# A change to a kernel

A Trainium2 kernel in raw Bass. Each change is traced through the code before it is run; then its result is given, and at the end why.

## The inputs

From the reference program:

~~~python
D_MODEL = 1024
BATCH = 1
SEQ = 1024
DEPTH = 1
DEC_BATCH = 1
DEC_SEQ = 32
PAST_LEN = 256
CHUNK = 64
EPS = 1e-6
NEG_INF = -1e30
MLA_HEADS = 8
QK_NOPE = 64
QK_ROPE = 32
V_DIM = 64
Q_RANK = 384
KV_RANK = 256
MLA_WIDTH = MLA_HEADS * V_DIM
ROPE_THETA = 10000.0
Q_BLOCK = 128
CONV_WIDTH = 512
CONV_K = 3
D_MIX = MLA_WIDTH + CONV_WIDTH
SPLITS = (Q_RANK, Q_RANK + KV_RANK, Q_RANK + KV_RANK + QK_ROPE,
          Q_RANK + KV_RANK + QK_ROPE + CONV_WIDTH,
          Q_RANK + KV_RANK + QK_ROPE + 2 * CONV_WIDTH)
D_IN = Q_RANK + KV_RANK + QK_ROPE + 3 * CONV_WIDTH
PEER_HEADS = 8
N_KEYS = 128
N_EXPERTS = N_KEYS * N_KEYS
PEER_TOPK = 16
PEER_DQ = 256
PEER_BLOCK = 128
kernel_name = "hymba_mla_shortconv_peer_stream_step"
_drawn_inputs = setup_inputs
def setup_inputs(seed: int = 0) -> dict:
    key = jax.random.key(seed)
    ks = jax.random.split(key, 24)
    nrm = lambda k, shape, s: jax.random.normal(k, shape, jnp.float32) * s
    gain = lambda k, shape: 1.0 + 0.02 * jax.random.normal(k, shape, jnp.float32)
    return {
        "x_prompt": nrm(ks[0], (BATCH, SEQ, D_MODEL), 1.0),
        "x_sample": nrm(ks[1], (DEC_BATCH, DEC_SEQ, D_MODEL), 1.0),
        "cache_kv_latent": nrm(ks[2], (DEPTH, DEC_BATCH, PAST_LEN, KV_RANK), 1.0),
        "cache_k_rope": nrm(ks[3], (DEPTH, DEC_BATCH, PAST_LEN, QK_ROPE), 1.0),
        "state_conv": nrm(ks[4], (DEPTH, DEC_BATCH, CONV_K - 1, CONV_WIDTH), 1.0),
        "g_attn_norm": gain(ks[5], (DEPTH, D_MODEL)),
        "w_in": nrm(ks[6], (DEPTH, D_MODEL, D_IN), D_MODEL ** -0.5),
        "g_q": gain(ks[7], (DEPTH, Q_RANK)),
        "w_uq": nrm(ks[8], (DEPTH, Q_RANK, MLA_HEADS * (QK_NOPE + QK_ROPE)), Q_RANK ** -0.5),
        "g_kv": gain(ks[9], (DEPTH, KV_RANK)),
        "w_ukv": nrm(ks[10], (DEPTH, KV_RANK, MLA_HEADS * (QK_NOPE + V_DIM)), KV_RANK ** -0.5),
        "w_conv": nrm(ks[11], (DEPTH, CONV_K, CONV_WIDTH), CONV_K ** -0.5),
        "g_mla_out": gain(ks[12], (DEPTH, MLA_WIDTH)),
        "g_conv_out": gain(ks[13], (DEPTH, CONV_WIDTH)),
        "w_out": nrm(ks[14], (DEPTH, D_MIX, D_MODEL), D_MIX ** -0.5),
        "g_ffn_norm": gain(ks[15], (DEPTH, D_MODEL)),
        "w_peer_q": nrm(ks[16], (DEPTH, D_MODEL, PEER_HEADS * PEER_DQ), D_MODEL ** -0.5),
        "peer_keys": nrm(ks[17], (DEPTH, PEER_HEADS, 2, N_KEYS, PEER_DQ // 2), (PEER_DQ // 2) ** -0.5),
        "peer_u": nrm(ks[18], (DEPTH, N_EXPERTS, D_MODEL), D_MODEL ** -0.5),
        "peer_v": nrm(ks[19], (DEPTH, N_EXPERTS, D_MODEL), PEER_HEADS ** -0.5),
        "g_final": gain(ks[20], (D_MODEL,)),
    }
def setup_inputs(seed=0):
    import zlib
    import numpy as np
    out = dict(_drawn_inputs(seed))
    spreads = {}
    factors = {'g_q': 3.389,
     'g_mla_out': 10.538,
     'g_conv_out': 9.952,
     'g_ffn_norm': 10.153,
     'g_final': 8.727}
    for name, (base, spread) in spreads.items():
        noise = np.random.default_rng([zlib.crc32(name.encode()), seed]).standard_normal(out[name].shape)
        drawn = base * np.exp(spread * noise) if base else spread * noise
        out[name] = __import__('jax').numpy.asarray(drawn.astype(out[name].dtype))
    for name, factor in factors.items():
        out[name] = (out[name] * factor).astype(out[name].dtype)
    return out
~~~

## The kernel

This version passes the check below. Parts that the changes do not touch are left out, as marked.

~~~python
from contextlib import ExitStack
import numpy as np
import concourse.bass as bass
from concourse import mybir
F32 = mybir.dt.float32
U32 = mybir.dt.uint32
ALU = mybir.AluOpType
ACT = mybir.ActivationFunctionType
AX = mybir.AxisListType
P = 128
D = 1024
KC = D // P
SEQ, DEC, PAST = 1024, 32, 256
TILES = SEQ // P
S_TILE = TILES
# ... lines 16 to 19 left out
H, NOPE, ROPE, VD = 8, 64, 32, 64
QK = NOPE + ROPE
HALF = ROPE // 2
SCALE = float(QK) ** -0.5
QR, KVR, CW, CK = 384, 256, 512, 3
QC, CC = QR // P, CW // P
NATW = QR + KVR + ROPE
NKEYS, TOPK, PH = 128, 16, 8
NEXP = NKEYS * NKEYS
SLOTS = PH * TOPK
KEYS = SEQ
KB = KEYS // P
NAT_BLOCKS = 6
IN_BLOCKS = NAT_BLOCKS + 3 * CC
PQ_BLOCKS = 2 * PH
BLOCKS = IN_BLOCKS + PQ_BLOCKS
WBUF = 2
RING = 4
# ... lines 38 to 45 stand in the diff
NCOLS = 39
def first(t):
    return isinstance(t, int) and t == 0
def sample(t):
    return isinstance(t, int) and t == S_TILE
# ... lines 51 to 55 left out
    def link(self, eng, ins, wait=None):
# ... lines 57 to 61 left out
def build(nc, a):
    with ExitStack() as ctx:
# ... lines 64 to 71 left out
        w_ukv = sb("w_ukv_sb", 2 * H * (NOPE + VD))
        keysT = sb("keysT_sb", PQ_BLOCKS * NKEYS)
# ... lines 74 to 85 left out
        idx_front = sb("idx_front", SLOTS, U32)
        idx_peer = sb("idx_peer", SLOTS, U32)
        idx_lead = sb("idx_lead", LEAD, U32)
        gate_front = sb("gate_front", SLOTS)
        gate_peer = sb("gate_peer", SLOTS)
        rope = sb("rope", ROPE)
        actT = sb("actT", KC * P)
        ckn = sb("ckn", KVR + ROPE)
        qT = sb("qT", H * P)
        cqT = qT[:, 0:QR]
        ckT = qT[:, QR:QR + KVR]
        uT = sb("uT", CC * (P + CK - 1))
        convT = sb("convT", CW)
        attn = convT
        convp = sb("convp", CC * (CK - 1))
# ... lines 101 to 104 left out
        ident = sb("ident", P)
        fold = sb("fold", DEC)
        ones = sb("ones", 1)
        bufA = sb("bufA", D)
        bufB = sb("bufB", D)
        diag = sb("diag", 2 * P)
        rtmp = bufA[:, D - 4 * H * HALF:D]
        tv = sb("tv", PQ_BLOCKS * TOPK)
        ti = sb("ti", PQ_BLOCKS * TOPK, U32)
        tif = sb("tif", 2 * TOPK)
        best = sb("best", SLOTS)
# ... lines 116 to 121 left out
        dots = sb("dots", SLOTS)
        gl = sb("gl", SLOTS)
        wk = sb("wk", SLOTS)
# ... lines 125 to 129 left out
        acc = ctx.enter_context(nc.psum_tensor("acc", [P, 2 * 512], F32))
# ... lines 131 to 134 left out
        def wait_apart(eng, s, value):
            eng.wait_ge(s, value)
            eng.sem_inc(s_passed["pool" if eng is nc.gpsimd else "dve"], 1)
# ... lines 138 to 159 left out
        s_ckn = sem("s_ckn")
        s_cqps = sem("s_cq_turned")
        s_cqT = sem("s_cqT")
# ... lines 163 to 166 left out
        s_kv = sem("s_kv_kept")
        s_qps = sem("s_q_ps")
        s_qn = sem("s_qn")
        s_qr = sem("s_q_rotated")
        s_qTps = sem("s_q_turned")
        s_qT = sem("s_qT")
# ... lines 173 to 222 left out
        act_p = Count(sem("s_act_peer"), 2 * SLOTS)
# ... lines 224 to 226 left out
        w_ukv_v = w_ukv[:, :].rearrange("p (k h c) -> p k h c", k=2, h=H)
        keysT_v = keysT[:, :].rearrange("p (b n) -> p b n", b=PQ_BLOCKS)
        wst_v = [w[:, :].rearrange("p (k n) -> p k n", k=KC) for w in wst]
        kT_v = kT[:, :].rearrange("p (h k) -> p h k", h=H)
        actT_v = actT[:, :].rearrange("p (k n) -> p k n", k=KC)
        uT_v = uT[:, :].rearrange("p (j n) -> p j n", j=CC)
# ... lines 233 to 239 stand in the diff
        pqT = bufB[:, 0:2 * P]
        s2 = bufA[:, 0:128]
        cand = bufA[:, 128:384]
        cand2 = bufA[:, 384:640]
        hot = bufA[:, 640:896].rearrange("p (k c) -> p k c", c=TOPK)
        Sb = [S0, S1]
        Tb = [T0, T1]
        Mb = [M0, M1]
# ... lines 248 to 252 left out
        def v3(ap, n):
            return ap.rearrange("p (k n) -> p k n", k=n)
        block = ctx.enter_context(nc.Block())
        @block.sync
        def _(sp):
            def load_block(t, b):
                if b >= WBUF or not isinstance(t, int) or t > 0:
                    sp.wait_ge(s_wused, BLOCKS * t + b - WBUF + 1)
                if b == NAT_BLOCKS - 1:
                    sp.dma_start(wst_v[b % WBUF][:, :, 0:ROPE],
                                 a["w_nar"].rearrange("p (k n) -> p k n", k=KC)).then_inc(s_w[b % WBUF], 16)
                else:
                    sp.dma_start(wst[b % WBUF][:, :], a["w_str"][b - (b >= NAT_BLOCKS)]).then_inc(s_w[b % WBUF], 16)
            def front(t, k):
                if k == 0:
                    if not first(t):
                        sp.wait_ge(s_handx, t)
                    if sample(t):
                        sp.dma_start(x_front[0:DEC, :], a["x_s"]).then_inc(s_x, 16)
                    else:
                        sp.dma_start(x_front[:, :], a["x_p"][bass.ds(t * P, P), :]).then_inc(s_x, 16)
                    if not first(t):
                        sp.wait_ge(s_ropeb, 1 * t)
                    sp.dma_start(rope[:, :], a["rope"][bass.ds(t * P, P), :]).then_inc(s_rope, 16)
                for b in range(BLOCKS):
                    if max(0, BLOCK_STEP[b] - 4) == k:
                        load_block(t, b)
                if sample(t) and k == 4:
                    sp.wait_ge(s_hps, 2 * t + 2)
# ... lines 282 to 288 stand in the diff
                        sp.dma_start(a["o_pe_s"], ckn[0:DEC, KVR:KVR + ROPE]).then_inc(s_kvst, 16)
                    else:
                        sp.dma_start(a["o_kv_p"][bass.ds(t * P, P), :], ckn[:, 0:KVR]).then_inc(s_kvst, 16)
                        sp.dma_start(a["o_pe_p"][bass.ds(t * P, P), :], ckn[:, KVR:KVR + ROPE]).then_inc(s_kvst, 16)
                if k == 40 and sample(t):
                    sp.wait_ge(s_carry, S_TILE + 1)
                    sp.dma_start(a["o_cv_p"], convp[:, :]).then_inc(s_cpst, 16)
                    sp.wait_ge(s_conv, CC * (t + 1))
                    sp.dma_start(a["o_cv_s"].rearrange("p (j n) -> p j n", j=CC),
                                 uT_v[:, :, DEC:DEC + CK - 1]).then_inc(s_cpst, 16)
            def store_y(t):
                sp.wait_ge(s_y, t + 1)
                if sample(t):
# ... lines 302 to 305 left out
            front(0, 0)
            for dst, src in ((g_kv, a["g_kv"].partition_broadcast(P)), (w_uq, a["w_uq"]), (w_ukv, a["w_ukv"])):
                sp.dma_start(dst[:, :], src).then_inc(s_const, 16)
            for k in range(1, SLOTS):
                front(0, k)
                if k == 14:
                    for dst, src in ((w_out, a["w_out"]), (g_ffn, a["g_ffn"].partition_broadcast(P)),
                                     (keysT, a["keysT"]), (g_fin, a["g_fin"].partition_broadcast(P))):
                        sp.dma_start(dst[:, :], src).then_inc(s_const2, 16)
            with sp.Fori(0, TILES - 1) as t:
                for k in range(SLOTS):
                    front(t + 1, k)
                store_y(t)
            for k in range(SLOTS):
                front(S_TILE, k)
            store_y(TILES - 1)
            sp.wait_ge(s_slot, SLOTS * TILES + RING)
            sp.wait_ge(s_idx, PH * (S_TILE + 1))
            sp.wait_ge(s_gate, S_TILE + 1)
            for q in range(PACK):
                rows = slice(q * DEC, (q + 1) * DEC)
                part = slice(q * PSLOTS, (q + 1) * PSLOTS)
                sp.dma_start(idx_peer[rows, 0:PSLOTS], idx_front[0:DEC, part]).then_inc(s_pack, 16)
                sp.dma_start(gate_peer[rows, 0:PSLOTS], gate_front[0:DEC, part]).then_inc(s_pack, 16)
                sp.dma_start(hf_peer[rows, :], hf_front[0:DEC, :]).then_inc(s_pack, 16)
            store_y(S_TILE)
            sp.wait_ge(s_yst, 16 * (S_TILE + 1))
            sp.wait_ge(s_kvst, 32 * (S_TILE + 1))
            sp.wait_ge(s_cpst, 32)
        @block.gpsimd
        def _(pool):
            pool.memset(ident[:, :], 0.0).then_inc(s_init, 1)
# ... lines 338 to 343 left out
            pool.affine_select(out=ident[:, :], in_=ident[:, :], compare_op=ALU.not_equal, fill=1.0, base=0,
# ... lines 345 to 351 left out
            def gather(tile, k, before, lead=LEAD):
# ... lines 353 to 356 left out
                if k < lead and k == RING - 1:
                    pool.tensor_copy(idx_peer[:, LEAD:SLOTS], idx_front[:, LEAD:SLOTS]).then_inc(s_handi, 1)
# ... lines 359 to 365 left out
            with pool.Fori(0, TILES - 1) as t:
                for k in range(SLOTS):
                    gather(t, k, SLOTS * t)
                hand(t + 1)
            for k in range(SLOTS):
                gather(TILES - 1, k, SLOTS * (TILES - 1))
            pool.wait_ge(s_pack, 16 * 3 * PACK)
            for k in range(PSLOTS):
                gather(S_TILE, k, SLOTS * TILES, lead=0)
        @block.tensor
        def _(pe):
            def turn(dst, src, rows=P):
                return pe.transpose(dst, src, ident[:, :])
            def w_ready(t, b):
                pe.wait_ge(s_w[b % WBUF], 16 * ((BLOCKS // WBUF) * t + b // WBUF + 1))
            def in_block(t, b):
                w_ready(t, b)
                w = wst_v[b % WBUF]
                if b < NAT_BLOCKS:
                    n = ROPE if b == NAT_BLOCKS - 1 else P
                    bank = Mb[b // QC]
                    at = (b % QC) * P
                    if b % QC == 0 and not first(t):
                        pe.wait_ge(s_pqT, PQ_BLOCKS * t)
                    for c in range(KC):
                        mm = pe.matmul(bank[:, at:at + n], actT_v[:, c, :], w[:, c, 0:n],
                                       start=(c == 0), stop=(c == KC - 1))
                    mm.then_inc(s_wused, 1)
                else:
                    j, part = divmod(b - NAT_BLOCKS, 3)
                    bank = Sb[j % 2]
                    if part == 0:
                        if j >= 2:
# ... lines 399 to 404 stand in the diff
                    mm.then_inc(s_wused, 1)
            def kv_stage(n, src, k):
                if k == 0:
                    if not first(n):
                        pe.wait_ge(s_kv, 3 * n)
                    for i, (lo, hi) in enumerate(((0, P), (P, 2 * P), (KVR + ROPE - QK, KVR + ROPE))):
                        mm = turn(T1[0:hi - lo, i * P:(i + 1) * P], src[:, lo:hi])
                    mm.then_inc(s_ckps, 1)
# ... lines 413 to 426 stand in the diff
                    mm.then_inc(s_kvps, 1)
            def front(t, k):
                n = S_TILE + 2 if sample(t) else t
                if k == 3:
# ... lines 431 to 434 left out
                    for c in range(KC):
                        mm = turn(Tb[c // 4][:, (c % 4) * P:(c % 4 + 1) * P], hnat[:, c * P:(c + 1) * P])
                        if c % 4 == 3:
                            mm.then_inc(s_hps, 1)
# ... lines 439 to 478 stand in the diff
                        if h % 4 == 3:
                            mm.then_inc(s_qTps, 1)
# ... lines 481 to 487 stand in the diff
                        mm = pe.matmul(T1[:, 0:1], csq[:, j, :], ones[:, 0:1], start=(j == 0), stop=(j == CC - 1))
                    mm.then_inc(s_css, 1)
                for h in range(H):
                    k0 = ATT_STEP + 4 * h
                    if k == k0:
                        if h == 0:
                            pe.wait_ge(s_qT, 2 * t + 2)
                            pe.wait_ge(s_conv, CC * t + CC)
                        else:
                            pe.wait_ge(s_sm, H * t + h)
                        for half in range(2):
# ... lines 499 to 505 stand in the diff
                        else:
                            pe.wait_ge(s_pTa, H * t + h)
                            pe.wait_ge(s_pTb, H * t + h)
                        for c in range(KB):
# ... lines 510 to 516 stand in the diff
                            mm = pe.matmul(M1[:, h * VD:(h + 1) * VD], bufB[:, c * P:(c + 1) * P],
# ... lines 518 to 530 stand in the diff
                            pe.wait_ge(s_const2, 16 * 4)
                        pe.wait_ge(s_mixc, t + 1)
                        pe.wait_ge(s_sm, H * t + H)
                    bank = (S0, S1, T1, M0)[i]
                    for c in range(4):
                        mm = pe.matmul(bank[:, :], actT_v[:, 4 * (i % 2) + c, :],
# ... lines 537 to 543 stand in the diff
                        if c % 4 == 3:
                            mm.then_inc(s_hfps, 1)
                for b in range(PQ_BLOCKS):
                    if k == BLOCK_STEP[IN_BLOCKS + b]:
                        if b == 0:
                            pe.wait_ge(s_hfT, 2 * t + 2)
                        if b >= 2:
                            pe.wait_ge(s_pqT, PQ_BLOCKS * t + b - 1)
                        w_ready(t, IN_BLOCKS + b)
                        w = wst_v[(IN_BLOCKS + b) % WBUF]
                        for c in range(KC):
# ... lines 555 to 561 stand in the diff
                        pe.matmul(Sb[b % 2][:, 0:P], pqT[:, (b % 2) * P:(b % 2 + 1) * P],
                                  keysT_v[:, b, :], start=True, stop=True).then_inc(s_s, 1)
            def slot(before, k, n, rows):
                pe.wait_ge(s_diag, before + k + 1)
                for half in range(2):
                    mm = pe.matmul(acc[0:rows, half * 512:(half + 1) * 512], diag[:, (k % 2) * P:(k % 2) * P + rows],
                                   ring[k % RING][:, D + half * 512:D + (half + 1) * 512],
                                   start=(k == 0), stop=(k == n - 1))
                mm.then_inc(s_slot, 1)
            for k in range(SLOTS):
                front(0, k)
            with pe.Fori(0, TILES - 1) as t:
                for k in range(SLOTS):
                    slot(SLOTS * t, k, SLOTS, P)
                    front(t + 1, k)
                pe.wait_ge(s_x2, t + 1)
            for k in range(SLOTS):
                slot(SLOTS * (TILES - 1), k, SLOTS, P)
                front(S_TILE, k)
            pe.wait_ge(s_x2, TILES)
            for k in range(PSLOTS):
                slot(SLOTS * TILES, k, PSLOTS, DEC)
        @block.scalar
        def _(act):
            def copy(out, in_, scale=1.0):
                return act.activation(out, in_, ACT.Copy, scale=scale)
            def root(src, n, c, count, junk):
                count.link(act, act.activation(junk, src, ACT.Square, accum_out=col(c)))
                return act.activation(col(c), col(c), ACT.Sqrt, bias=col(EPSC), scale=1.0 / n)
            def kv_stage(n, at, k):
                if k == 0:
                    act.wait_ge(s_ckT, n + 1)
                    copy(kT_v[NOPE:QK, :, bass.ds(at * P, P)],
                         T1[NOPE:QK, 2 * P:3 * P].unsqueeze(1).to_broadcast([ROPE, H, P])).then_inc(s_kpe, 1)
# ... lines 596 to 603 stand in the diff
            def front(t, k):
                n = S_TILE + 2 if sample(t) else t
                at = PAST // P if sample(t) else t
# ... lines 607 to 610 left out
                if k == 1:
                    act.wait_ge(s_x, 16 * (t + 1))
                    root(x_front[:, :], D, SSX, act_f, bufB[:, :]).then_inc(s_ssx, 1)
                if k == 2:
# ... lines 615 to 630 stand in the diff
                if k == BLOCK_STEP[2] + 1:
                    act.wait_ge(s_rz, t + 1)
                    copy(cqn, M0[:, 0:QR], col(RQ)).then_inc(s_cqn, 1)
# ... lines 634 to 678 stand in the diff
                for b in range(PQ_BLOCKS):
                    if k == BLOCK_STEP[IN_BLOCKS + b]:
                        act.wait_ge(s_wused, BLOCKS * t + IN_BLOCKS + b + 1)
# ... lines 682 to 688 stand in the diff
                act.wait_ge(s_xm, 2 * t + 2)
                if not first(t):
                    act.wait_ge(s_yst, 16 * t)
                copy(x_peer[:, :], x_front[:, :]).then_inc(s_handx, 1)
                act.wait_ge(s_gate, t + 1)
                copy(gate_peer[:, :], gate_front[:, :]).then_inc(s_handg, 1)
                act.wait_ge(s_handg, t + 1)
            def slot(before, k, eye, rows):
                act.wait_ge(s_dot, before + k + 1)
                act_p.link(act, act.activation(gl[:, k:k + 1], dots[:, k:k + 1], ACT.Gelu))
                act_p.link(act, copy(wk[:, k:k + 1], gl[:, k:k + 1], gate_peer[:, k:k + 1]))
                act.wait_ge(s_slot, before + k + RING - 1)
                copy(diag[:, (k % 2) * P:(k % 2) * P + rows], eye, wk[:, k:k + 1]).then_inc(s_diag, 1)
            def finish(t):
                act.wait_ge(s_x2, t + 1)
                act_y.start(t)
                root(x_peer[:, :], D, SS2, act_y, bufB[:, :]).then_inc(s_ss2, 1)
            for k in range(SLOTS):
                front(0, k)
# ... lines 708 to 723 stand in the diff
            act.wait_ge(s_yst, 16 * S_TILE)
            copy(x_peer[:, :], x_front[:, :]).then_inc(s_handx, 1)
            act.wait_ge(s_pack, 16 * 3 * PACK)
            act_p.start(TILES)
            for k in range(PSLOTS):
                slot(SLOTS * TILES, k, fold[:, :], DEC)
            finish(S_TILE)
        @block.vector
        def _(dve):
# ... lines 733 to 745 left out
            def kv_stage(n):
                dve.wait_ge(s_ckps, n + 1)
                dve.tensor_copy(ckT, T1[:, 0:KVR]).then_inc(s_ckT, 1)
            def top16(vals, idx, src, rest, link):
                link(dve.max(vals[:, 0:8], src))
                dve.max_index(idx[:, 0:8], vals[:, 0:8], src)
                link(dve.match_replace(rest, vals[:, 0:8], src, LOWEST))
                link(dve.max(vals[:, 8:16], rest))
                return dve.max_index(idx[:, 8:16], vals[:, 8:16], rest)
            def front(t, k):
                n = S_TILE + 2 if sample(t) else t
# ... lines 757 to 760 left out
                if k == 1:
# ... lines 762 to 765 left out
                    elif sample(t):
                        dve.tensor_copy(convp[:, :].rearrange("p (j n) -> p j n", j=CC), uT_v[:, :, P:P + CK - 1])
# ... lines 768 to 770 left out
                    if sample(t):
# ... lines 772 to 781 left out
                if k == 3:
                    if first(t):
                        dve.wait_ge(s_const, 16 * 4)
                    for half in range(2):
# ... lines 786 to 802 stand in the diff
                    if not first(t):
                        dve.wait_ge(s_kvst, 32 * t)
                    dve.scalar_tensor_tensor(out=ckn[:, 0:KVR], in0=M1[:, 0:KVR], scalar=col(RK), in1=g_kv[:, :],
# ... lines 806 to 825 stand in the diff
                        link(dve.tensor_tensor(u[:, CK - 1:CK - 1 + P], Sb[j % 2][:, 0:P],
                                               csb[:, (j % 2) * P:(j % 2 + 1) * P], ALU.mult))
                        link(dve.tensor_scalar(o, u[:, 0:P], w[0], None, ALU.mult))
                        for i in (1, 2):
# ... lines 830 to 839 stand in the diff
                    k0 = ATT_STEP + 4 * h
                    if k == k0:
# ... lines 842 to 845 left out
                            wait_apart(dve, s_pTps, 2 * H * t + 2 * h)
                        dve.tensor_tensor_reduce(bufA[:, :], Sps[:, :], mask[:, :], 1.0, LOWEST, ALU.add, ALU.max,
# ... lines 848 to 871 stand in the diff
                        ins = dve.scalar_tensor_tensor(out=x, in0=(S0, S1, T1, M0)[2 * half + i][:, :], scalar=col(c),
                                                       in1=x, op0=ALU.mult, op1=ALU.add)
                        if i == 0:
# ... lines 875 to 881 stand in the diff
                    link(rstd(SSM, RM))
# ... lines 883 to 894 stand in the diff
                                          va.unsqueeze(2).to_broadcast([P, TOPK, TOPK]),
                                          vb.unsqueeze(1).to_broadcast([P, TOPK, TOPK]), ALU.add)
# ... lines 897 to 907 left out
                        link(dve.scalar_tensor_tensor(out=pabf[:, 0:TOPK], in0=eab[:, 0:TOPK], scalar=float(NKEYS),
                                                      in1=eab[:, TOPK:2 * TOPK], op0=ALU.mult, op1=ALU.add))
# ... lines 910 to 922 stand in the diff
                    link(dve.reciprocal(gsum[:, PH:2 * PH], gsum[:, 0:PH]))
                    dve.tensor_tensor(g3, g3, gsum[:, PH:2 * PH].unsqueeze(2).to_broadcast([P, PH, TOPK]),
                                      ALU.mult).then_inc(s_gate, 1)
            def whole_front(t, k):
                if k == 0:
                    dve_f.start(t)
                front(t, k)
                if k == SLOTS - 1:
                    dve_f.end()
            def hand(t):
                dve.wait_ge(s_hf, t + 1)
                if not first(t):
                    dve.wait_ge(s_dot, SLOTS * t)
                dve.tensor_copy(hf_peer[:, :], hf_front[:, :]).then_inc(s_handh, 1)
                dve.wait_ge(s_handh, t + 1)
            def slot(t, k):
                dve.wait_ge(s_g[k % RING], 16 * ((SLOTS // RING) * t + k // RING + 1))
                u = ring[k % RING][:, 0:D]
                dve.tensor_tensor_reduce(u, u, hf_peer[:, :], 1.0, 0.0, ALU.mult, ALU.add,
                                         dots[:, k:k + 1]).then_inc(s_dot, 1)
            def finish(t):
                dve_y.start(t)
                dve.wait_ge(s_slot, RING + SLOTS * (t + 1) if not sample(t) else RING + SLOTS * TILES + PSLOTS)
                dve.wait_ge(s_handx, t + 1)
                rows = slice(0, DEC if sample(t) else P)
# ... lines 948 to 956 left out
            for k in range(SLOTS):
                whole_front(0, k)
            for q in range(PACK):
                rows = slice(q * DEC, (q + 1) * DEC)
# ... lines 961 to 974 stand in the diff
                slot(TILES, k)
            finish(S_TILE)
# ... lines 977 to 987 left out
def kernel(**inputs):
# ... lines 989 to 992 left out
    u0, b0, c0 = NATW, NATW + CW, NATW + 2 * CW
    order = [w_in[:, i * P:(i + 1) * P] for i in range(NAT_BLOCKS - 1)]
    for j in range(CC):
        order += [w_in[:, o + j * P:o + (j + 1) * P] for o in (u0, c0, b0)]
    col = lambda g: g.reshape(-1, P).T
    arrays = {
# ... lines 999 to 1012 left out
        "cols": np.concatenate([col(v["g_attn_norm"][0]), col(v["g_q"][0]), col(v["g_mla_out"][0]),
                                col(v["g_conv_out"][0]), *[col(w) for w in v["w_conv"][0]],
                                v["state_conv"][0, 0].reshape(CK - 1, CC, P).transpose(2, 1, 0).reshape(P, -1)],
# ... lines 1016 to 1018 left out
    outs = {
        "o_y_p": (SEQ, D), "o_y_s": (DEC, D), "o_kv_p": (SEQ, KVR), "o_pe_p": (SEQ, ROPE),
        "o_kv_s": (DEC, KVR), "o_pe_s": (DEC, ROPE), "o_cv_p": (P, CC * (CK - 1)), "o_cv_s": (P, CC * (CK - 1)),
# ... lines 1022 to 1028 left out
    conv = lambda x: x.reshape(P, CC, CK - 1).transpose(2, 1, 0).reshape(1, 1, CK - 1, CW)
# ... lines 1030 to 1032 left out
~~~

## The check

Each version is built for the chip and then run in the instruction-level simulator with its race detector on. The run must end, and the outputs must be finite and agree with the reference within bounds. A version can fail by a data race, a semaphore race, a deadlock, NaN or inf, wrong values, a read of memory that it has not written, or a refusal by the build. The simulator fills memory that was never written with NaN and refuses most reads of bytes that still belong to an earlier tile. The race detector takes semaphore waits and drains, with what follows from them, as order. Queue order serves between TensorE's matmuls and transposes, except in the row-tile case below; on another engine it does not order a compute instruction's write after an earlier compute instruction's read, whatever the distance. It also counts as data races, when nothing orders them, two engines on one PSUM bank and 32-partition quadrant, reads included; two matmuls from different row tiles of one tiling mode into one bank and quadrant; and two Pool instructions in which different Q7 cores both read or both write the same 16 partitions, the cores being counted from each operand's start partition. A wait on an engine's compute instruction covers its earlier compute instructions. Most reads of SBUF or PSUM bytes last written under another tensor's name are refused, padding included.

## Change 1, to the kernel above

~~~diff
--- before.py
+++ after.py
@@ -38,8 +38,10 @@
 LEAD = 2 * RING
 PACK = P // DEC
 PSLOTS = SLOTS // PACK
-BLOCK_STEP = [4 + 2 * b for b in range(IN_BLOCKS)] + [86 + 2 * b for b in range(PQ_BLOCKS)]
-ATT_STEP = 42
+BLOCK_STEP = [4 + 4 * b // 3 for b in range(IN_BLOCKS)] + [77 + 5 * b // 2 for b in range(PQ_BLOCKS)]
+ATT_STEP = 29
+LAG = 2
+PAST_STEPS = {6: ((0, 0),), 8: ((0, 1), (0, 2)), 9: ((1, 0),), 11: ((1, 1),), 13: ((1, 2),)}
 ACT_FRONT = 5
 DVE_FRONT = 186
 C_GATTN, C_GQ, C_GMLA, C_GCONV, C_WCONV, C_STATE = 0, 8, 11, 15, 19, 31
@@ -233,7 +235,7 @@
         conv_v = convT[:, :].rearrange("p (j n) -> p j n", j=CC)
         state_v = cols[:, C_STATE:C_STATE + 8].rearrange("p (j n) -> p j n", j=CC)
         past = bufA[:, 448:1024].rearrange("p (b n) -> p b n", b=2)
-        csq = bufA[:, 384:896].rearrange("p (j n) -> p j n", j=CC)
+        csq = bufB[:, 0:CW].rearrange("p (j n) -> p j n", j=CC)
         hnat = bufA
         cqn = bufA[:, 0:QR]
         qn = bufB[:, 0:H * QK]
@@ -282,7 +284,7 @@
                     sp.dma_start(past[:, :, 0:KVR], a["c_kv"].rearrange("(b p) n -> p b n", p=P)).then_inc(s_past, 16)
                     sp.dma_start(past[:, :, KVR:KVR + ROPE],
                                  a["c_pe"].rearrange("(b p) n -> p b n", p=P)).then_inc(s_past, 16)
-                if k == 17:
+                if k == 22:
                     sp.wait_ge(s_ckn, t + 1)
                     if sample(t):
                         sp.dma_start(a["o_kv_s"], ckn[0:DEC, 0:KVR]).then_inc(s_kvst, 16)
@@ -399,6 +401,8 @@
                             pe.wait_ge(s_conv, CC * t + j - 1)
                         elif not first(t):
                             pe.wait_ge(s_l1, PQ_BLOCKS * t)
+                            if sample(t):
+                                pe.wait_ge(s_kv, 3 * (TILES + 1) + 2)
                     for c in range(KC):
                         mm = pe.matmul(bank[:, part * P:(part + 1) * P], w[:, c, :], actT_v[:, c, :],
                                        start=(c == 0), stop=(c == KC - 1))
@@ -413,14 +417,18 @@
                 if k == 1:
                     pe.wait_ge(s_ckT, n + 1)
                     pe.wait_ge(s_kpe, n + 1)
+                    banks = Sb if src is not ckn else Tb
                     for half in range(2):
                         for h in range(4):
                             for c in range(2):
-                                mm = pe.matmul(Tb[half][0:NOPE, h * P:(h + 1) * P], w_ukv_v[:, c, 4 * half + h, 0:NOPE],
+                                mm = pe.matmul(banks[half][0:NOPE, h * P:(h + 1) * P], w_ukv_v[:, c, 4 * half + h, 0:NOPE],
                                                ckT[:, c * P:(c + 1) * P], start=(c == 0), stop=(c == 1))
                         mm.then_inc(s_kvps, 1)
                 if k == 2:
-                    pe.wait_ge(s_kv, 3 * n + 1)
+                    if src is ckn:
+                        pe.wait_ge(s_kv, 3 * n + 1)
+                    elif n == TILES + 1:
+                        pe.wait_ge(s_cqT, S_TILE + 1)
                     for c in range(2):
                         mm = pe.matmul(T0[:, :].rearrange("p (h c) -> p h c", h=H), ckT[:, c * P:(c + 1) * P],
                                        w_ukv_v[:, c, :, NOPE:NOPE + VD], start=(c == 0), stop=(c == 1))
@@ -439,40 +447,35 @@
                 if k == BLOCK_STEP[0]:
                     pe.wait_ge(s_hT, 2 * t + 2)
                 if sample(t):
-                    if k == 7:
+                    if k == 6:
                         pe.wait_ge(s_past, 32)
-                        kv_stage(TILES, past[:, 0, :], 0)
-                    if k == 8:
-                        kv_stage(TILES, past[:, 0, :], 1)
-                        kv_stage(TILES, past[:, 0, :], 2)
-                    if k == 9:
-                        kv_stage(TILES + 1, past[:, 1, :], 0)
-                    if k == 10:
-                        kv_stage(TILES + 1, past[:, 1, :], 1)
-                        kv_stage(TILES + 1, past[:, 1, :], 2)
-                if k == 11:
+                    for b, part in PAST_STEPS.get(k, ()):
+                        kv_stage(TILES + b, past[:, b, :], part)
+                if k == 10:
                     pe.wait_ge(s_cqn, t + 1)
                     if sample(t):
-                        pe.wait_ge(s_kv, 3 * n)
+                        pe.wait_ge(s_kv, 3 * TILES + 3)
                     for c in range(QC):
                         mm = turn(T0[:, c * P:(c + 1) * P], cqn[:, c * P:(c + 1) * P])
                     mm.then_inc(s_cqps, 1)
-                if k == 17:
+                if k == 14:
                     pe.wait_ge(s_ckn, t + 1)
                     kv_stage(n, ckn, 0)
-                if k in (19, 20):
-                    if k == 19:
+                if k in (13, 15):
+                    half = (k - 13) // 2
+                    if half == 0:
                         pe.wait_ge(s_cqT, t + 1)
-                    half = k - 19
+                    else:
+                        pe.wait_ge(s_ckn, t + 1)
                     for c in range(QC):
                         mm = pe.matmul(Mb[half][:, 0:QR], cqT[:, c * P:(c + 1) * P],
                                        w_uq_v[:, c, half * QR:(half + 1) * QR], start=(c == 0), stop=(c == QC - 1))
                     mm.then_inc(s_qps, 1)
+                if k == 17:
+                    kv_stage(n, ckn, 1)
+                if k == 20:
+                    kv_stage(n, ckn, 2)
                 if k == 21:
-                    kv_stage(n, ckn, 1)
-                if k == 23:
-                    kv_stage(n, ckn, 2)
-                if k == 25:
                     pe.wait_ge(s_qr, t + 1)
                     for h in range(H):
                         mm = turn(Mb[h // 4][0:QK, (h % 4) * P:(h % 4 + 1) * P], qn[:, h * QK:(h + 1) * QK])
@@ -481,7 +484,7 @@
                 for b in range(IN_BLOCKS):
                     if BLOCK_STEP[b] == k:
                         in_block(t, b)
-                if k == 41:
+                if k == 30:
                     pe.wait_ge(s_csq, t + 1)
                     pe.wait_ge(s_kv, 3 * n + 3)
                     for j in range(CC):
@@ -499,7 +502,7 @@
                             mm = pe.matmul(Sb[half][:, :], qT[0:QK, h * P:(h + 1) * P],
                                            kT_v[0:QK, h, half * 512:(half + 1) * 512], start=True, stop=True)
                         mm.then_inc(s_sc, 1)
-                    if k == k0 + 2:
+                    if k == k0 + 3:
                         pe.wait_ge(s_p, H * t + h + 1)
                         if h == 0:
                             pe.wait_ge(s_rc, t + 1)
@@ -510,7 +513,7 @@
                             mm = turn(Tb[c // 4][:, (c % 4) * P:(c % 4 + 1) * P], bufA[:, c * P:(c + 1) * P])
                             if c % 4 == 3:
                                 mm.then_inc(s_pTps, 1)
-                    if k == k0 + 3:
+                    if k == k0 + 5:
                         pe.wait_ge(s_pTa, H * t + h + 1)
                         pe.wait_ge(s_pTb, H * t + h + 1)
                         for c in range(KB):
@@ -518,13 +521,13 @@
                                            vv[:, (c * H + h) * VD:(c * H + h + 1) * VD],
                                            start=(c == 0), stop=(c == KB - 1))
                         mm.then_inc(s_pv, 1)
-                if k == 76:
+                if k == 65:
                     pe.wait_ge(s_at, t + 1)
                     for c in range(4):
                         mm = turn(T0[:, c * P:(c + 1) * P], attn[:, c * P:(c + 1) * P])
                     mm.then_inc(s_aps, 1)
-                if 78 <= k < 82:
-                    i = k - 78
+                if 67 <= k < 71:
+                    i = k - 67
                     if i == 0:
                         pe.wait_ge(s_mixa, t + 1)
                         if first(t):
@@ -537,7 +540,7 @@
                                        w_out_v[:, 4 * (i % 2) + c, (i // 2) * 512:(i // 2 + 1) * 512],
                                        start=(c == 0), stop=(c == 3))
                     mm.then_inc(s_wo, 1)
-                if k == 84:
+                if k == 75:
                     pe.wait_ge(s_hf, t + 1)
                     for c in range(KC):
                         mm = turn(Tb[c // 4][:, (c % 4) * P:(c % 4 + 1) * P], hf_front[:, c * P:(c + 1) * P])
@@ -555,7 +558,7 @@
                             mm = pe.matmul(Mb[b % 2][:, 0:P], w[:, c, :], actT_v[:, c, :],
                                            start=(c == 0), stop=(c == KC - 1))
                         mm.then_inc(s_wused, 1)
-                    if k == BLOCK_STEP[IN_BLOCKS + b] + 1:
+                    if k == BLOCK_STEP[IN_BLOCKS + b] + 3:
                         pe.wait_ge(s_pqT, PQ_BLOCKS * t + b + 1)
                         if b >= 2:
                             pe.wait_ge(s_l1, PQ_BLOCKS * t + b - 1)
@@ -596,8 +599,9 @@
                 if k == 1:
                     for half in range(2):
                         act.wait_ge(s_kvps, 3 * n + half + 1)
+                        banks = Sb if isinstance(n, int) and TILES <= n < TILES + 2 else Tb
                         copy(kT_v[0:NOPE, 4 * half:4 * half + 4, bass.ds(at * P, P)],
-                             v3(Tb[half][0:NOPE, :], 4)).then_inc(s_kv, 1)
+                             v3(banks[half][0:NOPE, :], 4)).then_inc(s_kv, 1)
                 if k == 2:
                     act.wait_ge(s_kvps, 3 * n + 3)
                     copy(vv[:, bass.ds(at * 512, 512)], T0[:, :]).then_inc(s_kv, 1)
@@ -615,16 +619,8 @@
                     act.wait_ge(s_rx, t + 1)
                     copy(hnat[:, :], x_front[:, :], col(RX)).then_inc(s_h, 1)
                 if sample(t):
-                    if k == 7:
-                        kv_stage(TILES, 0, 0)
-                    if k == 8:
-                        kv_stage(TILES, 0, 1)
-                        kv_stage(TILES, 0, 2)
-                    if k == 9:
-                        kv_stage(TILES + 1, 1, 0)
-                    if k == 10:
-                        kv_stage(TILES + 1, 1, 1)
-                        kv_stage(TILES + 1, 1, 2)
+                    for b, part in PAST_STEPS.get(k, ()):
+                        kv_stage(TILES + b, b, part)
                 if k == BLOCK_STEP[2]:
                     act.wait_ge(s_wused, BLOCKS * t + 3)
                     root(M0[:, 0:QR], QR, SSQ, act_f, bufB[:, 0:QR]).then_inc(s_ssz, 1)
@@ -634,45 +630,46 @@
                 if k == BLOCK_STEP[5]:
                     act.wait_ge(s_wused, BLOCKS * t + 6)
                     root(M1[:, 0:KVR], KVR, SSK, act_f, bufB[:, QR:QR + KVR]).then_inc(s_ssz, 1)
-                if k == 17:
+                if k == 14:
                     if first(t):
                         act.wait_ge(s_init, 11)
                     kv_stage(n, at, 0)
-                if k in (19, 20):
-                    act.wait_ge(s_qps, 2 * t + k - 18)
-                    copy(qn[:, (k - 19) * QR:(k - 18) * QR], Mb[k - 19][:, 0:QR]).then_inc(s_qn, 1)
-                if k == 21:
+                if k in (13, 15):
+                    half = (k - 13) // 2
+                    act.wait_ge(s_qps, 2 * t + half + 1)
+                    copy(qn[:, half * QR:(half + 1) * QR], Mb[half][:, 0:QR]).then_inc(s_qn, 1)
+                if k == 17:
                     kv_stage(n, at, 1)
-                if k == 23:
+                if k == 20:
                     kv_stage(n, at, 2)
                 for j in range(CC):
                     if k == BLOCK_STEP[NAT_BLOCKS + 3 * j + 2]:
                         act.wait_ge(s_wused, BLOCKS * t + NAT_BLOCKS + 3 * j + 3)
                         copy(csb[:, (j % 2) * P:(j % 2 + 1) * P], Sb[j % 2][:, P:2 * P]).then_inc(s_c, 1)
-                if k == 40:
+                if k == 27:
                     act.wait_ge(s_conv, CC * t + CC)
                     act.activation(csq, conv_v, ACT.Square).then_inc(s_csq, 1)
-                if k == 41:
+                if k == 30:
                     act.wait_ge(s_css, t + 1)
                     act.activation(col(SSC), T1[:, 0:1], ACT.Sqrt, bias=col(EPSC), scale=1.0 / CW).then_inc(s_ssc, 1)
                 for h in range(H):
                     k0 = ATT_STEP + 4 * h
-                    if k == k0 + 1:
+                    if k == k0:
                         act.wait_ge(s_nm, H * t + h + 1)
                         act.activation(bufA[:, :], bufA[:, :], ACT.Exp, bias=nm[:, h:h + 1], scale=SCALE,
                                        accum_out=rs[:, h:h + 1]).then_inc(s_p, 1)
-                    if k == k0 + 2:
+                    if k == k0 + 3:
                         act.wait_ge(s_pTps, 2 * H * t + 2 * h + 2)
                         if h > 0:
                             act.wait_ge(s_pv, H * t + h)
                         copy(bufB[:, 512:1024], T1[:, :]).then_inc(s_pTb, 1)
-                if k == 75:
+                if k == 63:
                     act.wait_ge(s_at, t + 1)
                     root(attn[:, :], CW, SSA, act_f, bufB[:, 0:CW]).then_inc(s_ssa, 1)
-                if k == 82:
+                if k == 71:
                     act.wait_ge(s_xm, 2 * t + 2)
                     root(x_front[:, :], D, SSM, act_f, bufB[:, :]).then_inc(s_ssm, 1)
-                if k == 84:
+                if k == 75:
                     for half in range(2):
                         act.wait_ge(s_hfps, 2 * t + half + 1)
                         copy(actT[:, half * 512:(half + 1) * 512], Tb[half][:, :]).then_inc(s_hfT, 1)
@@ -682,7 +679,7 @@
                         if b >= 2:
                             act.wait_ge(s_s, PQ_BLOCKS * t + b - 1)
                         copy(pqT[:, (b % 2) * P:(b % 2 + 1) * P], Mb[b % 2][:, 0:P]).then_inc(s_pqT, 1)
-                if k == 123:
+                if k == 120:
                     act.wait_ge(s_best, t + 1)
                     act.activation(gate_front[:, :], gate_front[:, :], ACT.Exp).then_inc(s_ge, 1)
             def hand(t):
@@ -708,16 +705,20 @@
             hand(0)
             with act.Fori(0, TILES - 1) as t:
                 act_p.start(t)
-                for k in range(SLOTS):
-                    slot(SLOTS * t, k, ident[:, :], P)
-                    front(t + 1, k)
+                for k in range(SLOTS + LAG):
+                    if k < SLOTS:
+                        slot(SLOTS * t, k, ident[:, :], P)
+                    if k >= LAG:
+                        front(t + 1, k - LAG)
                 act_p.end()
                 finish(t)
                 hand(t + 1)
             act_p.start(TILES - 1)
-            for k in range(SLOTS):
-                slot(SLOTS * (TILES - 1), k, ident[:, :], P)
-                front(S_TILE, k)
+            for k in range(SLOTS + LAG):
+                if k < SLOTS:
+                    slot(SLOTS * (TILES - 1), k, ident[:, :], P)
+                if k >= LAG:
+                    front(S_TILE, k - LAG)
             act_p.end()
             finish(TILES - 1)
             act.wait_ge(s_xm, 2 * S_TILE + 2)
@@ -786,17 +787,17 @@
                         dve.wait_ge(s_hps, 2 * t + half + 1)
                         dve.tensor_tensor(actT_v[:, 4 * half:4 * half + 4, :], v3(Tb[half][:, :], 4),
                                           gain(C_GATTN + 4 * half, 4), ALU.mult).then_inc(s_hT, 1)
-                if k == BLOCK_STEP[2]:
+                if k == BLOCK_STEP[2] + 1:
                     dve.wait_ge(s_ssz, 2 * t + 1)
                     rstd(SSQ, RQ).then_inc(s_rz, 1)
-                if sample(t) and k == 7:
-                    kv_stage(TILES)
-                if sample(t) and k == 9:
-                    kv_stage(TILES + 1)
-                if k == 11:
+                if sample(t):
+                    for b, part in PAST_STEPS.get(k, ()):
+                        if part == 0:
+                            kv_stage(TILES + b)
+                if k == 10:
                     dve.wait_ge(s_cqps, t + 1)
                     dve.tensor_tensor(v3(cqT, QC), v3(T0[:, 0:QR], QC), gain(C_GQ, QC), ALU.mult).then_inc(s_cqT, 1)
-                if k == BLOCK_STEP[5]:
+                if k == BLOCK_STEP[5] + 1:
                     dve.wait_ge(s_ssz, 2 * t + 2)
                     link(rstd(SSK, RK))
                     dve.wait_ge(s_rope, 16 * (t + 1))
@@ -806,20 +807,20 @@
                                              op0=ALU.mult, op1=ALU.mult)
                     rotate(M1[:, KVR:KVR + ROPE].unsqueeze(1), ckn[:, KVR:KVR + ROPE].unsqueeze(1), 1,
                            link).then_inc(s_ckn, 1)
-                if k == 17:
+                if k == 14:
                     kv_stage(n)
-                if k == 20:
+                if k == 16:
                     dve.wait_ge(s_qn, 2 * t + 2)
                     pe_part = qn.rearrange("p (h c) -> p h c", h=H)[:, :, NOPE:QK]
                     rotate(pe_part, pe_part, H, link).then_inc(s_qr, 1)
                     dve.wait_ge(s_qr, t + 1)
                     dve.tensor_copy(rtmp[:, 0:1], rope[:, 0:1]).then_inc(s_ropeb, 1)
-                if k == 25:
+                if k == 21:
                     for half in range(2):
                         dve.wait_ge(s_qTps, 2 * t + half + 1)
                         dve.tensor_copy(qT[0:QK, half * 512:(half + 1) * 512], Mb[half][0:QK, :]).then_inc(s_qT, 1)
                 for j in range(CC):
-                    if k == BLOCK_STEP[NAT_BLOCKS + 3 * j + 2]:
+                    if k == BLOCK_STEP[NAT_BLOCKS + 3 * j + 2] + 1:
                         dve.wait_ge(s_c, CC * t + j + 1)
                         u, o = uT_v[:, j, :], conv_v[:, j, :]
                         w = [cols[:, C_WCONV + CC * i + j:C_WCONV + CC * i + j + 1] for i in range(CK)]
@@ -830,10 +831,10 @@
                             link(dve.scalar_tensor_tensor(out=o, in0=u[:, i:i + P], scalar=w[i], in1=o,
                                                           op0=ALU.mult, op1=ALU.add))
                         dve.tensor_tensor(o, o, Sb[j % 2][:, 2 * P:3 * P], ALU.mult).then_inc(s_conv, 1)
-                if k == 40:
+                if k == 28:
                     dve.wait_ge(s_conv, CC * t + CC)
                     dve.tensor_tensor(actT_v[:, 4:8, :], conv_v, gain(C_GCONV, CC), ALU.mult).then_inc(s_mixc, 1)
-                if k == 41:
+                if k == 31:
                     dve.wait_ge(s_ssc, t + 1)
                     rstd(SSC, RC).then_inc(s_rc, 1)
                 for h in range(H):
@@ -848,24 +849,24 @@
                                                  mx[:, h:h + 1]).then_inc(s_sm, 1)
                         dve.wait_ge(s_sm, H * t + h + 1)
                         dve.tensor_scalar(nm[:, h:h + 1], mx[:, h:h + 1], -SCALE, None, ALU.mult).then_inc(s_nm, 1)
-                    if k == k0 + 2:
+                    if k == k0 + 3:
                         dve.wait_ge(s_pTps, 2 * H * t + 2 * h + 1)
                         if h > 0:
                             dve.wait_ge(s_pv, H * t + h)
                         dve.tensor_copy(bufB[:, 0:512], T0[:, :]).then_inc(s_pTa, 1)
-                if k == 74:
+                if k == 62:
                     dve.wait_ge(s_pv, H * t + H)
                     link(dve.reciprocal(ri[:, :], rs[:, :]))
                     dve.tensor_tensor(attn[:, :].rearrange("p (h c) -> p h c", h=H),
                                       M1[:, :].rearrange("p (h c) -> p h c", h=H),
                                       ri[:, :].unsqueeze(2).to_broadcast([P, H, VD]), ALU.mult).then_inc(s_at, 1)
-                if k == 76:
+                if k == 65:
                     dve.wait_ge(s_ssa, t + 1)
                     link(rstd(SSA, RA))
                     dve.wait_ge(s_aps, t + 1)
                     dve.tensor_tensor(actT_v[:, 0:4, :], v3(T0[:, :], 4), gain(C_GMLA, 4), ALU.mult).then_inc(s_mixa, 1)
-                if k in (79, 81):
-                    half = (k - 79) // 2
+                if k in (68, 70):
+                    half = (k - 68) // 2
                     x = x_front[:, half * 512:(half + 1) * 512]
                     for i, c in ((0, RA), (1, RC)):
                         dve.wait_ge(s_wo, 4 * t + 2 * half + i + 1)
@@ -875,7 +876,7 @@
                             link(ins)
                         else:
                             ins.then_inc(s_xm, 1)
-                if k == 83:
+                if k == 72:
                     dve.wait_ge(s_ssm, t + 1)
                     if first(t):
                         dve.wait_ge(s_const2, 16 * 4)
@@ -883,12 +884,12 @@
                     dve.scalar_tensor_tensor(out=hf_front[:, :], in0=x_front[:, :], scalar=col(RM), in1=g_ffn[:, :],
                                              op0=ALU.mult, op1=ALU.mult).then_inc(s_hf, 1)
                 for b in range(PQ_BLOCKS):
-                    if k == BLOCK_STEP[IN_BLOCKS + b] + 2:
+                    if k == BLOCK_STEP[IN_BLOCKS + b] + 3:
                         wait_apart(dve, s_s, PQ_BLOCKS * t + b + 1)
                         top16(tv[:, b * TOPK:(b + 1) * TOPK], ti[:, b * TOPK:(b + 1) * TOPK],
                               Sb[b % 2][:, 0:P], s2, link_apart).then_inc(s_l1, 1)
                 for h in range(PH):
-                    if k == BLOCK_STEP[IN_BLOCKS + 2 * h + 1] + 3:
+                    if k == BLOCK_STEP[IN_BLOCKS + 2 * h + 1] + 4:
                         dve.wait_ge(s_l1, PQ_BLOCKS * t + 2 * h + 2)
                         va, vb = (tv[:, (2 * h + i) * TOPK:(2 * h + i + 1) * TOPK] for i in range(2))
                         dve.tensor_tensor(cand.rearrange("p (a b) -> p a b", a=TOPK),
@@ -910,13 +911,13 @@
                         if h == 0 and not first(t):
                             dve.wait_ge(s_handi, 2 * t)
                         dve.tensor_copy(idx_front[:, h * TOPK:(h + 1) * TOPK], pabf[:, 0:TOPK]).then_inc(s_idx, 1)
-                if k == 123:
+                if k == 120:
                     b3 = best[:, :].rearrange("p (h c) -> p h c", h=PH)
                     g3 = gate_front[:, :].rearrange("p (h c) -> p h c", h=PH)
                     if not first(t):
                         dve.wait_ge(s_handg, 1 * t)
                     dve.tensor_tensor(g3, b3, b3[:, :, 0:1].to_broadcast([P, PH, TOPK]), ALU.subtract).then_inc(s_best, 1)
-                if k == 124:
+                if k == 121:
                     g3 = gate_front[:, :].rearrange("p (h c) -> p h c", h=PH)
                     dve.wait_ge(s_ge, t + 1)
                     link(dve.tensor_reduce(gsum[:, 0:PH], g3, AX.X, ALU.add))
@@ -961,14 +962,18 @@
                 dve.tensor_copy(fold[rows, :], ident[rows, rows]).then_inc(s_fold, 1)
             hand(0)
             with dve.Fori(0, TILES - 1) as t:
-                for k in range(SLOTS):
-                    slot(t, k)
-                    whole_front(t + 1, k)
+                for k in range(SLOTS + LAG):
+                    if k < SLOTS:
+                        slot(t, k)
+                    if k >= LAG:
+                        whole_front(t + 1, k - LAG)
                 finish(t)
                 hand(t + 1)
-            for k in range(SLOTS):
-                slot(TILES - 1, k)
-                whole_front(S_TILE, k)
+            for k in range(SLOTS + LAG):
+                if k < SLOTS:
+                    slot(TILES - 1, k)
+                if k >= LAG:
+                    whole_front(S_TILE, k - LAG)
             finish(TILES - 1)
             dve.wait_ge(s_pack, 16 * 3 * PACK)
             for k in range(PSLOTS):
~~~

### Trace

1. Hunks in order.
- Constants: BLOCK_STEP, ATT_STEP=29, LAG, PAST_STEPS.
- csq moves from bufA[384:896] to bufB[0:512].
- SP stores ckn at k=22.
- PE: in_block adds `pe.wait_ge(s_kv, 3 * (TILES + 1) + 2)` for the sample. Past kv_stage uses S0/S1 for part 1. Part 2 waits depend on src. Most other steps are renumbered.
- ACT: the same banks, the same renumbering, and slot/front skewed by LAG.
- DVE: renumbered and skewed by LAG.

2. Steps. Input blocks 0..17 fall at 4,5,6,8,9,10,12,13,14,16,17,18,20,21,22,24,25,26. Query blocks fall at 77,79,82,84,87,89,...,112,114. Attention h starts at 29+4h (29..57), transposes at +3 (last 60), PV at +5 (last 62). Latest DVE uses are 114+4=118, then 120 and 121, all below 128.

3. Can LAG=2 deadlock? ACT front k follows ACT slot k+2, which waits `s_slot >= before+k+2+RING-1`. s_slot is offset by RING, as `RING + SLOTS * (t + 1)` in finish shows, so slots 0..k must be done. PE issues slot k just before front k, so PE front k may wait for ACT or DVE front k, but not for a later ACT front. Slot k+2 on DVE needs gather k+2. The gather's waits are left out; a four-deep ring needs slot k-2, already issued. The fit is tight with no slack on ACT, so every PE wait on ACT must name a producer at the same step or earlier; on DVE this is the safe choice.

4. PE waits against producers:
- k=10 s_cqn: ACT 7, from s_rz at DVE 7, from s_ssz at ACT 6.
- k=13 s_cqT: DVE 10. k=14 and 15 s_ckn: DVE 11, fed by ACT 10.
- k=17 s_ckT, s_kpe: 14. k=20 s_kv 3n+1: ACT 17. k=21 s_qr: DVE 16, s_qn from ACT 15.
- Block 12 (k=20) s_conv +1: DVE 15. Block 15 (k=24) s_conv +2: DVE 19.
- k=29 s_qT: DVE 21; s_conv +4: DVE 27. k=30 s_csq: ACT 27. k=32 s_rc: DVE 31.
- k=65 s_at: 62. k=67 s_mixa: 65. k=75 s_hf: 72. k=77 s_hfT: 75.
None is later. DVE and ACT waits on PE are at the same step or earlier: DVE 62 on s_pv from PE 62, DVE 68 on s_wo from PE 67 and 68, DVE 70 on PE 69 and 70.

5. Sample stages, n=8. PE 6 waits s_kv 24 and turns past block 0 into T1, s_ckps 9. DVE 6 and ACT 6 set s_ckT and s_kpe to 9. PE 8 writes S0/S1, with s_kvps 25,26, then T0, 27. ACT 8 selects Sb because n is the int 8, and sets s_kv 25,26,27. S0/S1 were last read by frame 7's DVE top16; this frame's s_hT wait covers it.
n=9: PE 9 waits s_kv 27, turns into T1; the earlier T1 reads are covered by s_ckT 9 and s_kpe 9. PE 11 writes S0/S1; ACT 11 raises s_kv to 28,29. Block 6 at PE 12 writes S0 and waits 3*9+2=29, so ACT has left both banks.
T0: PE 10 waits s_kv 27, then the cq turn; DVE 10 reads. PE 13 part 2 waits `s_cqT, S_TILE + 1`. s_kvps 30, then ACT 13 gives s_kv 30. PE 14 with n=10 waits 30.

6. Does `src is not ckn` agree with ACT's test? Ordinary calls pass ckn itself, so Tb; ACT has n=0, a loop value, or 10, so Tb. Past calls agree on Sb.

7. Does past in bufA[448:1024] meet another writer? cqn ends at 384. rtmp starts at 512, and rotate first uses it at DVE 11. DVE 9 waited s_ckps 10, issued after both past turns. The loading DMA waited s_hps. SP at k=4 first loads block 3, waiting for block 1 at PE 5; PE 6 alone needs s_past. No cycle.

8. ckT shares qT. The n=9 part 2 reads it at PE 13; DVE 14 overwrites after s_ckps 11, issued later on PE. The n=10 part 2 reads at PE 20; DVE 21 writes qT after s_qTps, issued at PE 21. A wait covers earlier PE work, and cqT's reads (13, 15) too.

9. M0 at PE 13: its last reader was the cqn copy, waited at 10. M1 at PE 15: ACT's root and DVE's ckn work, covered by s_ckn. T0/T1 at PE 17: s_cqT, s_ckT and s_kpe, plus the s_kv 30 waited at 14 in the sample. At 21 the turns into M0/M1 follow s_qn through s_qr.

10. Does csq in bufB overwrite live qn? PE reads qn at 21. DVE 21 waits both s_qTps and later increments s_conv to 4t+4; ACT 27 waits that value. PE reads csq at 30. DVE and ACT write bufB for h=0 only after s_pTps from PE 32, later on the same queue. That is closed. bufA at DVE 29 no longer conflicts with csq; the rtmp writes are covered by DVE 28's wait on its own s_conv.

11. Attention now starts at 29, but the wait `s_kv, 3 * n + 3` stands at 30. Is kT read too early? h=0 reads head 0, written by the first half, which s_kv 3n+1 covers at PE 20. Moreover s_conv 4t+4 depends on s_c from ACT 26, after ACT 20; all three copies are covered. The h=0 transpose into T0/T1 at 32 follows the 30 wait; T1[:,0:1] is released by s_ssc to s_rc.
S0/S1 at 29 are released by s_conv 4t+4.

12. Attention pipeline, h=1: scores at 33 wait s_sm; DVE 33 waits `s_pTps, 2 * H * t + 2 * h`, from PE 32, before bufA is overwritten. PV 0 at 34 reads bufB; the overwrites at DVE/ACT 36 wait s_pv H*t+1. PE 36 waits s_pTa/s_pTb for T0/T1. h=7: PV at 62, s_pv H*t+8, M1 read by DVE 62. M1's groups finish one by one on disjoint columns, so per the Trainium skill's PSUM page a `first_mm` clears bits, not finished data.

13. actT[4:8] is overwritten at DVE 28; the last reader is block 17 at 26. DVE 27 waits s_c, which ACT posts after s_wused for that block. Halves 0:4 at 65 and the full rewrite at 75 follow s_aps and s_hfps.

14. Output and queries. w_out uses S0,S1,T1,M0 at 67..70; T1 is released by s_pTb, waited at 62. Query b=2 at 82: ACT waits s_s +1, from PE 80; PE waits s_pqT. The b=1 key product also falls at 82; the loop emits b=1 before b=2, so the pqT and S orders stand. The b=2 product at 85 waits s_l1 +1, DVE 80. DVE order is 80,82,83,85,87,88: head work follows its second list. s2 is rewritten after the linked `dve.max`, which covers the preceding read.

15. Counters: link and wait_apart calls keep their number, so 186 and 5 stay valid. The five act_f roots (SSX, SSQ, SSK, SSA, SSM) remain. Diag alternation still waits for PE slot k-2. Weight loads still wait for block b-2. The ckn store at 22 precedes the next DVE 11 wait on `s_kvst, 32 * t`.
PE first uses w_uq at 13; DVE 3 waited s_const and s_hT carries it.

16. No fault was found. The riskiest access is the sample's past keys in S0/S1 beside the conv blocks, closed by the wait for s_kv 29; next the exact LAG fit, closed by step 4. Omitted gather and rotate lines leave a small remainder. The forecast is a pass.

Verdict before the run: it passes the check (chance of passing: 87 in 100).

### Result

The version passed the check.

## Why change 1 passed

A near version failed with a data race:

~~~text
RaceCondition: Single-core race (core 0)
WRITE(qT) without proper synchronization with prior op READ(qT) which is PE instruction #141, but this WRITE is only synchronized with PE instructions through #136.
Prior Instruction I-2330 :  PE Matmult wait:S[s_kv_kept]>=1 out=[dt.float32@T0_set:[[512, 128], [1, 512]]] in=[dt.float32@w_ukv_sb_set+64:[[2048, 128], [128, 8], [1, 64]], dt.float32@qT_set+384:[[1024, 128], [1, 128]]] start_tensor_calc=True stop_tensor_calc=False tile_size=(128, 128) tile_position=(0, 0) 
Current Instruction I-8945 : DVE TensorCopy wait:S[s_q_turned]>=1 out=[dt.float32@qT_set:[[1024, 96], [1, 512]]] in=[dt.float32@M0_set:[[512, 96], [1, 512]]]  update:S[s_qT]++1
~~~

From that version to this one:

~~~diff
--- before.py
+++ after.py
@@ -476,5 +476,5 @@
                 if k == 20:
                     kv_stage(n, ckn, 2)
-                if k == 19:
+                if k == 21:
                     pe.wait_ge(s_qr, t + 1)
                     for h in range(H):
@@ -816,5 +816,5 @@
                     dve.wait_ge(s_qr, t + 1)
                     dve.tensor_copy(rtmp[:, 0:1], rope[:, 0:1]).then_inc(s_ropeb, 1)
-                if k == 19:
+                if k == 21:
                     for half in range(2):
                         dve.wait_ge(s_qTps, 2 * t + half + 1)
~~~

The tightest place is `qT`, which also holds `ckT = qT[:, QR:QR + KVR]`, columns 384 to 639. At step 20 PE's `kv_stage(n, ckn, 2)` still reads `ckT` for the values. At step 21 DVE's `tensor_copy(qT[0:QK, half * 512:(half + 1) * 512], ...)` overwrites it, and the first half already covers columns 384 to 511.

Only `dve.wait_ge(s_qTps, 2 * t + half + 1)` guards that write. A wait on a PE compute instruction covers earlier PE compute instructions (the stated check). So the head transposes that raise `s_qTps` must be issued after the value matmuls. With `if k == 21:` they are.

The near version had both blocks at step 19, ahead of step 20. Its message shows this: the value matmul reading `qT_set+384` is PE #141, while the DVE write, waiting `S[s_q_turned]>=1`, is ordered only through #136.

The other new risks hold too. The sample's past keys in `S0`/`S1` are copied out before block 6, by `pe.wait_ge(s_kv, 3 * (TILES + 1) + 2)`, that is 29. With LAG = 2 every PE wait checked names a producer at its own step or earlier.

On a chip. No chip run of this version is shown, and a pass in the simulator leaves that open.

The trace in hindsight. The forecast was right. Step 8 decided it: it paired the PE read of `ckT` at 20 with the DVE write of `qT` at 21, closed by `s_qTps` from PE 21, the pair in the near version's message. It spoke of n=10, but the same order holds for every t. The ending ranked the past keys and the LAG fit as riskier than this alias, though a near version broke here. Step 3 rested on left-out gather waits and step 7 on the left-out body of `rotate`; step 15 took 186 as unchanged without seeing every link. The pass settles these for the simulator only.

To carry over. When steps of a software pipeline are renumbered, list each buffer's aliases and check, for every overwrite, that it is ordered after the last read through any alias: by a wait on that read or, where the read is a compute instruction's, on a later compute instruction of the reader's queue, directly (as with `ckT` inside `qT`) or through another engine's wait, or by what follows from a drain.
